# A change to a kernel

A Trainium2 kernel in Tile. Each change is traced through the code before it is run; then its result is given, and at the end why.

## The inputs

From the reference program:

~~~python
D_MODEL = 2048
BATCH = 1
SEQ = 256
DEPTH = 2
MLSTM_HEADS = 4
MLSTM_V_DIM = D_MODEL // (2 * MLSTM_HEADS)
MLSTM_QK_DIM = MLSTM_V_DIM // 2
MLSTM_CHUNK = 64
CONV_WIDTH = 4
HEAD_DIM = 64
ATTN_HEADS = D_MODEL // (2 * HEAD_DIM)
KV_HEADS = 4
WINDOW = 128
ATTN_BLOCK = WINDOW
D_FF = 4 * D_MODEL
NORM_EPS = 1e-6
N_MOD = 6
MLSTM_QK_W = MLSTM_HEADS * MLSTM_QK_DIM
MLSTM_V_W = MLSTM_HEADS * MLSTM_V_DIM
ATTN_Q_W = ATTN_HEADS * HEAD_DIM
ATTN_KV_W = KV_HEADS * HEAD_DIM
D_MIX = MLSTM_V_W + ATTN_Q_W
IN_SIZES = (MLSTM_QK_W, MLSTM_QK_W, MLSTM_V_W, MLSTM_V_W, MLSTM_HEADS, MLSTM_HEADS, ATTN_Q_W, ATTN_KV_W, ATTN_KV_W)
D_IN = sum(IN_SIZES)
N_A_LAYERS = DEPTH // 2
N_B_LAYERS = DEPTH - N_A_LAYERS
S5_WIDTH = D_MODEL
S5_GROUP = 16
S5_GROUPS = S5_WIDTH // S5_GROUP
S5_STATE = 64
DT_MIN = 1e-3
DT_MAX = 1e-1
FOX_HEAD_DIM = 128
FOX_HEADS = D_MODEL // FOX_HEAD_DIM
FOX_WIDTH = FOX_HEADS * FOX_HEAD_DIM
Q_BLOCK = 128
RMS_EPS = 1e-6
NEG_INF = -1e30
def setup_inputs(seed=0):
    out = dict(first_inputs(seed))
    for name, value in second_inputs(seed + 1).items():
        if name != "x":
            out[name + "_2"] = value
    return out
def setup_inputs(seed=0):
    import zlib
    import numpy as np
    out = dict(_drawn_inputs(seed))
    spreads = {}
    factors = {'conv_b': 8.0,
     'b_i': 8.0,
     'g_mlstm_head': 3.274,
     'norm_post_2': 3.005,
     's5_a_re_2': 8.0,
     's5_b_glu_2': 8.0,
     'kv_norm_2': 4.75}
    for name, (base, spread) in spreads.items():
        noise = np.random.default_rng([zlib.crc32(name.encode()), seed]).standard_normal(out[name].shape)
        drawn = base * np.exp(spread * noise) if base else spread * noise
        out[name] = jnp.asarray(drawn.astype(out[name].dtype))
    for name, factor in factors.items():
        out[name] = (out[name] * factor).astype(out[name].dtype)
    return out
~~~

## The kernel

This version passes the check below. Parts that the changes do not touch are left out, as marked.

~~~python
from collections import deque
from contextlib import ExitStack
import concourse.bass as bass
import concourse.tile as tile
from concourse import mybir
from concourse._compat import with_exitstack
F32 = mybir.dt.float32
F32R = mybir.dt.float32r
AF = mybir.ActivationFunctionType
ALU = mybir.AluOpType
AX = mybir.AxisListType
D = 2048
# ... lines 13 to 25 left out
    if len(shape) == 4:
        return v.rearrange("p (a b c) -> p a b c", b=shape[2], c=shape[3])
    if len(shape) == 5:
        return v.rearrange("p (a b c d) -> p a b c d", b=shape[2], c=shape[3], d=shape[4])
    return v
def flat(a):
    return a.rearrange("p a b -> p (a b)")
class Net:
    def __init__(self, ctx, tc, A, plan):
        self.ctx, self.tc, self.nc, self.A = ctx, tc, tc.nc, A
        self.plan = [it + (j,) for it in plan for j in range(2)]
        pool = lambda name, bufs, **k: ctx.enter_context(tc.tile_pool(name=name, bufs=bufs, **k))
        PS = dict(space=bass.MemoryType.PSUM)
        self.p_const = pool("const", 1)
        self.p_raw = pool("raw", RAW_BUFS)
        self.p_w = pool("w", W_BUFS)
        self.p_slot = pool("slot", N_SLOT)
        self.p_mid = pool("mid", N_MID)
        self.p_tab = pool("tab", 3)
        self.p_st = pool("st", 2)
        self.p_cols = pool("cols", 4)
        self.p_dram = pool("dram", 1, space=bass.MemoryType.DRAM)
        self.ps_g = pool("ps_g", 4, **PS)
        self.ps_m = pool("ps_m", 4, **PS)
        self.yctx = None
        self.y_pool()
        self.ident = self.const("ident", [128, 128])
        self.onesw = self.const_set("onesw", [128, 256], 1.0)
        self.mhalf = self.const_set("mhalf", [128, 16], -0.5)
        self.dma_at = 0
        self.proc_at = 0
        self.raws = deque()
        self.halves = deque()
        self.made = 0
        self.used = 0
        self.slack = 1
        self.later = []
        self.ada_pend = deque()
# ... lines 64 to 69 stand in the diff
            self.yctx.close()
        self.yctx = self.ctx.enter_context(ExitStack())
        self.p_y = self.yctx.enter_context(
            self.tc.tile_pool(name="h" if h else "y", bufs=1 if h else 4, reuse_waits="tile"))
    def const(self, name, shape):
        t = self.p_const.tile(shape, F32, name=name, tag=name)
        self.nc.sync.dma_start(out=t, in_=self.A[name])
        return t
    def const_set(self, name, shape, v):
        t = self.p_const.tile(shape, F32, name=name, tag=name)
        self.nc.gpsimd.memset(t, v)
        return t
    def slot(self, shape, dt=F32, name="s", pool=None):
        n = 1
        for s in shape[1:]:
            n *= s
        assert n <= SLOT, shape
        pool = pool or self.p_slot
        t = pool.tile([128, SLOT], dt, name=name, tag="slot")
        return shaped(t[:, :n], shape)
    def wide(self, name, pool=None):
        ts = [self.slot([128, 1024], name=name, pool=pool) for _ in range(2)]
        return lambda n: ts[n // 2][:, (n % 2) * 512:(n % 2) * 512 + 512]
    def mid(self, w=512, name="mid", shape=None):
        t = self.p_mid.tile([128, 512], F32, name=name, tag="mid")
        return shaped(t[:, :w], shape) if shape else t[:, :w]
    def bank(self, name="pm"):
        return self.ps_m.tile([128, 512], F32, name=name, tag="pm")
    def gbank(self):
        return self.ps_g.tile([128, 512], F32, name="pg", tag="pg")
    def stat(self, w, name):
        return self.p_st.tile([128, w], F32, name=name, tag=name)
    def load_x(self, src=None):
        src = src or self.dx
        self.x = [self.wide("x") for _ in range(2)]
        for t in range(2):
            for h in range(2):
                pair = self.x[t]
# ... lines 108 to 117 left out
            if it[0] == "w" and self.made + 1 > self.used + W_BUFS - self.slack:
                break
            self.load_to(self.proc_at + RAW_BUFS)
            raw = self.raws.popleft()
            if it[0] == "w":
                self.split(raw)
            else:
                self.ada_block(it, raw)
            self.proc_at += 1
        self.load_to(self.proc_at + RAW_BUFS)
    def load_to(self, n):
        while self.dma_at < min(n, len(self.plan)):
            it = self.plan[self.dma_at]
            r = self.p_raw.tile([128, 1024], F32, name="raw", tag="raw")
            j = it[4]
            self.nc.sync.dma_start(out=r, in_=self.A[it[1]][it[2], it[3]][:, j * 1024:(j + 1) * 1024])
            self.raws.append(r)
            self.dma_at += 1
    def split(self, raw):
        nc = self.nc
        wh = self.p_w.tile([128, 1024], F32R, name="wh", tag="wh")
        wl = self.p_w.tile([128, 1024], F32R, name="wl", tag="wl")
        nc.scalar.activation(out=wh, in_=raw, func=AF.Copy)
        nc.vector.tensor_sub(wl, raw, wh.bitcast(F32))
        self.halves.append((wh, wl))
        self.made += 1
    def take(self):
        if not self.halves:
            self.pump()
        return self.halves.popleft()
    def done(self):
        self.tick()
        now, self.later = self.later, []
        for d, fn in now:
            if d <= 0:
                fn()
            else:
                self.later.append((d - 1, fn))
# ... lines 156 to 162 stand in the diff
                    break
                except StopIteration:
                    q.popleft()
    def defer(self, d, fn):
        self.later.append((d, fn))
    def drain(self, q=None):
        q = self.bg if q is None else q
        while q:
            for _ in q.popleft():
                pass
    def ada_setup(self):
        nc = self.nc
        c = self.const("c_col", [128, KT])
        self.bada = self.const("bada_col", [128, 2, 6, KT])
        self.gpre = self.const("gpre_col", [128, 2, 2, KT])
        th = self.stat(KT, "cth")
        nc.scalar.activation(out=th, in_=c, func=AF.Tanh, scale=0.5)
        self.cact = self.p_const.tile([128, KT], F32, name="cact", tag="cact")
        nc.vector.scalar_tensor_tensor(out=self.cact, in0=th, scalar=1.0, in1=c, op0=ALU.add, op1=ALU.mult)
        nc.vector.tensor_scalar(out=self.cact, in0=self.cact, scalar1=0.5, scalar2=None, op0=ALU.mult)
    def ada_block(self, it, raw):
        nc = self.nc
        _, name, n, kb, h = it
        if kb == 0 and h == 0:
            while len(self.ada_pend) >= 2:
                self.ada_run()
            self.ada_acc = self.mid(name="acc")
        acc = self.ada_acc
        for j in range(2):
            s = raw[:, j * 512:(j + 1) * 512]
            i = kb * 4 + h * 2 + j
            c = self.cact[:, i:i + 1]
            if i == 0:
                nc.vector.tensor_scalar(out=acc, in0=s, scalar1=c, scalar2=None, op0=ALU.mult)
            else:
                nc.vector.scalar_tensor_tensor(out=acc, in0=s, scalar=c, in1=acc, op0=ALU.mult, op1=ALU.add)
        if kb == 3 and h == 1:
            self.ada_pend.append((int(name[-1]), n // 4, n % 4, acc))
# ... lines 201 to 209 left out
        ps = self.bank()
# ... lines 211 to 251 left out
    def new_xt(self, n=KT):
        return ([self.slot([128, 4, 256], F32R, name="xh") for _ in range(n // 4)],
                [self.slot([128, 4, 256], F32R, name="xl") for _ in range(n // 4)])
    def modulate(self, src, hi, lo, gain=None, shift=None):
# ... lines 256 to 260 left out
        if shift is None:
            for m in range(4):
                g = gain[:, m:m + 1]
                nc.scalar.activation(out=hi[:, m], in_=src[:, m], func=AF.Copy, scale=g)
# ... lines 265 to 269 left out
        for a in range(0, 4, n):
            f = self.mid(n * w, "hf", [128, n, w])
            for m in range(n):
                g, h = gain[:, a + m:a + m + 1], shift[:, a + m:a + m + 1]
                if m % 2:
                    nc.scalar.activation(out=f[:, m], in_=src[:, a + m], func=AF.Identity, scale=g, bias=h)
# ... lines 276 to 281 left out
        ps = self.bank("tp")
# ... lines 283 to 307 left out
        nc.tensor.matmul(ps, lhsT=x[0][:, s], rhs=wh, start=start, stop=False)
        nc.tensor.matmul(ps, lhsT=x[0][:, s], rhs=wl, start=False, stop=False)
        nc.tensor.matmul(ps, lhsT=x[1][:, s], rhs=wh, start=False, stop=stop)
    def mm_feat(self, ps, x, wh, wl, start, stop):
        nc = self.nc
        nc.tensor.matmul(ps, lhsT=wh, rhs=x[0], start=start, stop=False)
        nc.tensor.matmul(ps, lhsT=wh, rhs=x[1], start=False, stop=False)
        nc.tensor.matmul(ps, lhsT=wl, rhs=x[0], start=False, stop=stop)
    def g_tok(self, xt, kts, head=None, tail=None):
        ps = [self.gbank() for _ in range(2)]
# ... lines 318 to 326 left out
        if head:
            ws = [self.take() for _ in range(a)]
# ... lines 329 to 339 left out
        if tail:
            ws = [self.take() for _ in range(nh - b)]
# ... lines 342 to 348 left out
    def g_feat(self, xt, kts):
        ps = [self.gbank() for _ in range(2)]
# ... lines 351 to 378 left out
        ps = self.gbank()
# ... lines 380 to 404 left out
    def scaled(self, t, r, st):
        sc = []
        for n in range(4):
            v = self.mid(name="sc")
            self.nc.scalar.activation(out=v, in_=self.x[t](n), func=AF.Copy, scale=r)
            sc.append(v)
        st["sc", t] = sc
    def finish(self, st, last, spec, y_of):
# ... lines 413 to 417 left out
        ps = last(tail)
# ... lines 419 to 424 left out
        self.rows_to_xt(lambda b: st["sc", 0][b], xt, 0, 4, spec)
        y_of(1, ps[1])
        self.tile_tail(1, st, spec)
        return xt, lambda: self.rows_to_xt(lambda b: st["sc", 1][b], xt, 1, 4, spec)
    def out_proj(self, xt, kts, gg, spec):
        nc = self.nc
        st = dict(ys=[self.wide("y", self.p_y) for _ in range(2)], ssq=[self.stat(4, f"ossq{t}") for t in range(2)])
# ... lines 432 to 453 left out
    def mlp(self, l, xt, hook, spec):
        nc = self.nc
        st = dict(ys=[self.wide("ya", self.p_y) for _ in range(2)], ssq=[self.stat(4, f"ossq{t}") for t in range(2)])
# ... lines 457 to 496 left out
    def start(self):
        self.load_x(self.A["x"])
        self.dx = self.A["x"]
        self.ada_setup()
        self.mixer_consts()
        self.fox_consts()
        self.s5_consts()
        keep = [self.slot([128, 4, 256], name="xn") for _ in range(4)]
        st = {}
        for t in range(2):
            ss = self.stat(4, f"x2{t}")
            for n in range(4):
                self.square(self.x[t](n), ss[:, n:n + 1])
            s = self.stat(1, "x2s")
            self.nc.vector.tensor_reduce(out=s, in_=ss, axis=AX.X, op=ALU.add)
            self.scaled(t, self.rs(s, D), st)
            self.rows_to_xt(lambda b: st["sc", t][b], None, t, 4, dict(keep=keep))
        xt = self.new_xt()
        key = ("col", 0, 0)
        def built(b):
            c = self.ada_state[key]
            s = slice(b * 4, b * 4 + 4)
            self.modulate(keep[b], xt[0][b], xt[1][b], c[:, 1, s], c[:, 0, s])
        self.on_scale = built
        self.pump()
        self.ada_flush()
        self.on_scale = None
        return xt
    def mixer_consts(self):
        self.mask = self.const("cmask", [128, 128])
        self.sinks = self.p_const.tile([128, 2, 16], F32, name="sinks", tag="sinks")
        self.nc.sync.dma_start(out=self.sinks, in_=self.A["sinks"].to_broadcast([128, 2, 16]))
        self.gbias = self.const("gbias", [64, 2])
        self.convw = self.const("convw", [128, 2, 8, 5])
        self.gattn = self.const("gattn", [128, 2, 8])
    def attn_gen(self, l, qT, kT, va, ha):
        nc = self.nc
        mx = self.p_st.tile([128, 2, 16], F32, name="mx", tag="mx")
        den = self.p_st.tile([128, 2, 16], F32, name="den", tag="den")
        heads = [(8 * m + 4 * e + a, m, a, 64 * e) for m in range(2) for e in range(2) for a in range(4)]
        st, tabs = {}, {}
# ... lines 538 to 544 stand in the diff
            tab = tabs.pop(i)
            ps = self.bank("sc")
            q = qT[m][p0:p0 + 64, j]
            nc.tensor.matmul(ps[:, 0:128], lhsT=q[:, 0:128], rhs=kT[p0:p0 + 64, m, 0:128], start=True, stop=True)
            nc.tensor.matmul(ps[:, 128:384], lhsT=q[:, 128:256], rhs=kT[p0:p0 + 64, m, 0:256], start=True, stop=True)
            s = self.mid(384, "s")
            nc.vector.tensor_tensor_reduce(out=s[:, 0:128], in0=ps[:, 0:128], in1=tab[:, 128:256], scale=1.0,
                                           scalar=NEG, op0=ALU.add, op1=ALU.max, accum_out=mx[:, 0, h:h + 1])
            nc.vector.tensor_tensor_reduce(out=s[:, 128:384], in0=ps[:, 128:384], in1=tab, scale=1.0,
                                           scalar=NEG, op0=ALU.add, op1=ALU.max, accum_out=mx[:, 1, h:h + 1])
            nm = self.stat(2, "nm")
            nc.vector.tensor_scalar(out=nm, in0=mx[:, :, h], scalar1=self.sinks[:, l, h:h + 1],
                                    scalar2=-1.0, op0=ALU.max, op1=ALU.mult)
            nc.scalar.activation(out=s[:, 0:128], in_=s[:, 0:128], func=AF.Exp, bias=nm[:, 0:1],
                                 accum_out=den[:, 0, h:h + 1])
            nc.scalar.activation(out=s[:, 128:384], in_=s[:, 128:384], func=AF.Exp, bias=nm[:, 1:2],
                                 accum_out=den[:, 1, h:h + 1])
            es = self.stat(2, "es")
            nc.scalar.activation(out=es, in_=nm, func=AF.Exp, bias=self.sinks[:, l, h:h + 1])
            nc.vector.tensor_tensor(out=den[:, :, h], in0=den[:, :, h], in1=es, op=ALU.add)
            st[i] = s
        def flip(i):
            s = st.pop(i)
            ps = self.bank("pt")
            for b in range(3):
                nc.tensor.transpose(ps[:, b * 128:(b + 1) * 128], s[:, b * 128:(b + 1) * 128], self.ident)
            pt = self.mid(384, "pt")
            nc.scalar.activation(out=pt, in_=ps[:, 0:384], func=AF.Copy)
            st["p", i] = pt
        def pv(i):
            h = heads[i][0]
            pt = st.pop(("p", i))
            if i % 4 == 0:
                st["o"] = self.bank("o")
            o = st["o"]
            e = i % 4
            c = slice(h // 4 * 64, h // 4 * 64 + 64)
            nc.tensor.matmul(o[:, e * 64:e * 64 + 64], lhsT=pt[:, 0:128], rhs=va[:, 0, c], start=True, stop=True)
# ... lines 583 to 605 left out
    def ha_gen(self, l, ha, axt):
        nc = self.nc
        scs = []
        for t in range(2):
# ... lines 610 to 616 left out
            sc = []
            for i in range(2):
                v = self.mid(name="sc")
                nc.scalar.activation(out=v, in_=ha[t][:, i * 512:(i + 1) * 512], func=AF.Copy, scale=r)
                sc.append(v)
            scs.append(sc)
            if t == 1:
                self.rows_to_xt(lambda b: scs[0][b], axt, 0, 2, dict(gain=self.gattn[:, l]))
            yield
        yield
        self.rows_to_xt(lambda b: scs[1][b], axt, 1, 2, dict(gain=self.gattn[:, l]))
        yield
    def gate_gen(self, l, pg, out):
        nc = self.nc
        gt = [self.slot([128, 4, 256], name="gate") for _ in range(2)]
        R = lambda i, p=0: gt[i // 4][p:p + 32, i % 4]
        f = R(0, 32)
        nc.scalar.activation(out=f, in_=pg[32:64, 0:256], func=AF.Identity, bias=self.gbias[32:64, l:l + 1])
        nc.scalar.activation(out=R(1), in_=pg[0:32, 0:256], func=AF.Identity, bias=self.gbias[0:32, l:l + 1])
        yield
        a = R(2, 32)
        nc.vector.scalar_tensor_tensor(out=a, in0=f, scalar=-1.0, in1=f, op0=ALU.mult, op1=ALU.max)
        nc.scalar.activation(out=a, in_=a, func=AF.Exp, scale=-1.0)
        nc.scalar.activation(out=a, in_=a, func=AF.Ln, bias=1.0)
        yield
        one = self.onesw[0:32, :]
        nc.vector.scalar_tensor_tensor(out=a, in0=f, scalar=0.0, in1=a, op0=ALU.min, op1=ALU.subtract)
        nc.vector.tensor_copy(R(3), a)
        nc.vector.tensor_tensor_scan(out=R(4), data0=one, data1=R(3), initial=0.0, op0=ALU.mult, op1=ALU.add)
        nc.vector.tensor_tensor(out=R(1), in0=R(1), in1=R(4), op=ALU.subtract)
        nc.vector.tensor_tensor_scan(out=R(5), data0=one, data1=R(1), initial=0.0, op0=ALU.mult, op1=ALU.max)
        nc.vector.tensor_tensor(out=R(6), in0=R(4), in1=R(5), op=ALU.add)
        negu = self.p_st.tile([32, 256], F32, name="negu", tag="negu", bufs=1)
        nc.vector.tensor_scalar(out=negu, in0=R(5), scalar1=-1.0, scalar2=None, op0=ALU.mult)
        nc.scalar.activation(out=R(7), in_=R(6), func=AF.Exp, scale=-1.0)
        yield
        yield
        ps = self.bank("gt")
        for t in range(2):
            for i, r in enumerate((1, 7)):
                nc.tensor.transpose(ps[:, (t * 2 + i) * 32:(t * 2 + i) * 32 + 32], R(r)[:, t * 128:(t + 1) * 128],
                                    self.ident[0:32, 0:32])
        cols = self.p_st.tile([128, 2, 2, 32], F32, name="gcol", tag="gcol")
        nc.vector.tensor_copy(cols.rearrange("p a b c -> p (a b c)"), ps[:, 0:128])
# ... lines 661 to 667 stand in the diff
            for e in range(2):
# ... lines 669 to 678 stand in the diff
                                           op0=ALU.add, op1=ALU.mult)
    def mlstm_gen(self, qk, vm, gs, num, sc):
        nc = self.nc
        cols, negu = gs["cols"], gs["negu"]
        st = {}
        def stage_a(h):
            psA, psB = self.bank("sA"), self.bank("sB")
            q, k = qk[0][:, h], qk[1][:, h]
            nc.tensor.matmul(psA[:, 0:256], lhsT=k[:, 0:128], rhs=q, start=True, stop=True)
            nc.tensor.matmul(psA[:, 256:384], lhsT=k[:, 128:256], rhs=q[:, 128:256], start=True, stop=True)
            for o, r in ((0, 0), (128, 128), (256, 128)):
                nc.tensor.matmul(psB[:, o:o + 128], lhsT=self.ident[0:32, h:h + 1].to_broadcast([32, 128]),
                                 rhs=negu[:, r:r + 128], start=True, stop=(o == 128))
                if o != 128:
                    nc.tensor.matmul(psB[:, o:o + 128], lhsT=self.ident, rhs=self.mask, start=False, stop=True)
            e = self.mid(384, "e")
            nc.scalar.activation(out=e[:, 0:256], in_=psB[:, 0:256], func=AF.Exp, bias=cols[:, 0, 0, h:h + 1])
            nc.scalar.activation(out=e[:, 256:384], in_=psB[:, 256:384], func=AF.Exp, bias=cols[:, 1, 0, h:h + 1])
            pt = self.mid(384, "mp")
            nc.vector.scalar_tensor_tensor(out=pt, in0=psA[:, 0:384], scalar=0.25 * 128.0 ** -0.5, in1=e,
                                           op0=ALU.mult, op1=ALU.mult)
            st[h] = pt
        def stage_b(h):
            pt = st.pop(h)
            for t in range(2):
                pn = self.bank("pn")
                if t == 0:
                    nc.tensor.matmul(pn[:, 0:257], lhsT=pt[:, 0:128], rhs=vm[0][:, h], start=True, stop=True)
                else:
                    nc.tensor.matmul(pn[:, 0:257], lhsT=pt[:, 128:256], rhs=vm[0][:, h], start=True, stop=False)
                    nc.tensor.matmul(pn[:, 0:257], lhsT=pt[:, 256:384], rhs=vm[1][:, h], start=False, stop=True)
                nc.scalar.activation(out=num[t][:, h], in_=pn[:, 0:257], func=AF.Copy)
                self.square(pn[:, 0:256], sc[:, 0, t, h:h + 1])
        for i in range(6):
            if i >= 2:
                stage_b(i - 2)
            if i < 4:
                stage_a(i)
            if i in (1, 2, 3, 5):
                yield
        a, b = sc[:, 1], sc[:, 2]
        for t in range(2):
            d = num[t][:, :, 256]
# ... lines 722 to 724 left out
        nc.vector.tensor_tensor(out=a, in0=sc[:, 0], in1=b, op=ALU.mult)
# ... lines 726 to 730 left out
    def hm_gen(self, l, c, ps, gh, num, sc, hxt):
        nc = self.nc
        th = []
        for t in range(2):
            v = self.mid(name="th")
            nc.scalar.activation(out=v, in_=ps[t], func=AF.Tanh, scale=0.5)
            nc.vector.scalar_tensor_tensor(out=v, in0=v, scalar=1.0, in1=gh, op0=ALU.add, op1=ALU.mult)
            th.append(v)
        yield
        for t in range(2):
            for h in range(2):
                o = th[t][:, h * 256:h * 256 + 256]
                nc.vector.scalar_tensor_tensor(out=o, in0=num[t][:, 2 * c + h, 0:256],
                                               scalar=sc[:, 2, t, 2 * c + h:2 * c + h + 1], in1=o,
                                               op0=ALU.mult, op1=ALU.mult)
        yield
        for t in range(2):
            self.put(hxt, c, t, self.flip4(self.quads(th[t])), {})
        yield
    def mixer(self, l, xt, hook, spec):
        nc = self.nc
        vm = [self.slot([128, 4, 257], name="vm") for _ in range(2)]
        def v_out(c, ps):
            for t in range(2):
                nc.scalar.activation(out=vm[t][:, 2 * c:2 * c + 2, 0:256],
                                     in_=ps[t].rearrange("p (h d) -> p h d", d=256), func=AF.Copy)
        for t in range(2):
            nc.gpsimd.memset(vm[t][:, :, 256:257], 1.0)
        v_out(0, self.g_tok(xt, range(KT), head=hook))
        pf, pt = self.g_mixed(xt)
        kva = self.slot([128, 4, 256], name="kva")
        kT, va = kva[:, 0:2], kva[:, 2:4]
        nc.scalar.activation(out=flat(kT), in_=pf, func=AF.Copy)
        nc.vector.tensor_copy(flat(va), pt)
        ha = [self.slot([128, 1024], name="ha", pool=self.p_y) for _ in range(2)]
        qT = {}
        for m in range(2):
            ps = self.g_feat(xt, range(KT))
            qT[m] = self.slot([128, 4, 256], name="qT")
            for b in range(2):
                nc.scalar.activation(out=flat(qT[m][:, b * 2:b * 2 + 2]), in_=ps[b], func=AF.Copy, scale=0.125)
            if m == 0:
# ... lines 773 to 797 stand in the diff
    def sincos(self, th, sn, cs, w):
        nc = self.nc
        TT, TS, ST = nc.vector.tensor_tensor, nc.vector.tensor_scalar, nc.vector.scalar_tensor_tensor
        t = [self.mid(w, "sct") for _ in range(3)]
        k, y2, p = t
        big = 12582912.0
        TS(out=k, in0=th, scalar1=0.15915494309189535, scalar2=big, op0=ALU.mult, op1=ALU.add)
        TS(out=k, in0=k, scalar1=big, scalar2=None, op0=ALU.subtract)
        for c in (6.28125, 0.0019353071693331003, 1.0253131677018246e-11):
            ST(out=th, in0=k, scalar=-c, in1=th, op0=ALU.mult, op1=ALU.add)
        TS(out=th, in0=th, scalar1=0.5, scalar2=None, op0=ALU.mult)
        TT(out=y2, in0=th, in1=th, op=ALU.mult)
        yield
        f = 1.0
        co = [1.0]
        for n in range(1, 16):
            f *= n
            co.append(1.0 / f)
        TS(out=p, in0=y2, scalar1=-co[15], scalar2=None, op0=ALU.mult)
        for n in (13, 11, 9, 7, 5, 3):
            sg = 1.0 if (n // 2) % 2 == 0 else -1.0
            ST(out=p, in0=p, scalar=sg * co[n], in1=y2, op0=ALU.add, op1=ALU.mult)
        ST(out=p, in0=p, scalar=1.0, in1=th, op0=ALU.add, op1=ALU.mult)
        yield
        TS(out=k, in0=y2, scalar1=-co[14], scalar2=None, op0=ALU.mult)
        for n in (12, 10, 8, 6, 4, 2):
            sg = 1.0 if (n // 2) % 2 == 0 else -1.0
            ST(out=k, in0=k, scalar=sg * co[n], in1=y2, op0=ALU.add, op1=ALU.mult)
        TS(out=k, in0=k, scalar1=1.0, scalar2=None, op0=ALU.add)
        ST(out=sn, in0=p, scalar=2.0, in1=k, op0=ALU.mult, op1=ALU.mult)
        ST(out=cs, in0=p, scalar=-2.0, in1=p, op0=ALU.mult, op1=ALU.mult)
        TS(out=cs, in0=cs, scalar1=1.0, scalar2=None, op0=ALU.add)
        yield
    def s5_consts(self):
        self.gs5 = self.const("gs5", [128, KT])
        self.dcol = self.const("dcol", [128, 32])
        self.i16 = self.const("i16", [128, 16])
        self.bglu = self.const("bglu", [128, KT])
# ... lines 836 to 842 left out
    def s5_tables(self):
# ... lines 844 to 860 left out
        A = self.p_st.tile([128, 2, 128], F32, name="abar", tag="abar", bufs=1)
# ... lines 862 to 911 left out
        def kstage(qq, ct, bb, cn):
            pk = [self.bank("kk") for _ in range(2)]
# ... lines 914 to 938 left out
        pend = deque()
        zr = None
        for qq in range(18):
            if qq < 16:
                fetch(qq + 1)
                cb = cbs.pop(qq)
# ... lines 945 to 961 left out
            if qq < 16:
# ... lines 963 to 969 left out
                nc.vector.tensor_copy(cn[:, 0], cb[:, 0, 0])
                TS(out=cn[:, 1], in0=cb[:, 0, 1], scalar1=-1.0, scalar2=None, op0=ALU.mult)
                cc = [co[:, r, 64 + qq * 4:64 + qq * 4 + 4].unsqueeze(2).to_broadcast([128, 4, 16]) for r in range(2)]
                g4 = lambda a: a.rearrange("p (g c) -> p g c", c=16)
                t64 = g4(tm[:, 0:64])
                TT(out=g4(bb[:, 0, 0:64]), in0=g4(cb[:, 1, 0]), in1=cc[0], op=ALU.mult)
                TT(out=t64, in0=g4(cb[:, 1, 1]), in1=cc[1], op=ALU.mult)
                TT(out=bb[:, 0, 0:64], in0=bb[:, 0, 0:64], in1=tm[:, 0:64], op=ALU.subtract)
                TT(out=g4(bb[:, 1, 0:64]), in0=g4(cb[:, 1, 0]), in1=cc[1], op=ALU.mult)
                TT(out=t64, in0=g4(cb[:, 1, 1]), in1=cc[0], op=ALU.mult)
                TT(out=bb[:, 1, 0:64], in0=bb[:, 1, 0:64], in1=tm[:, 0:64], op=ALU.add)
                pend.append((qq, ct, bb, cn))
            yield
        ebs = {}
        def fetch2(b):
            if b < 16:
                et = self.slot([128, 8, 2, 64], name="et")
                bt = self.slot([128, 8, 2, 64], name="bt")
                for j in range(8):
                    nc.gpsimd.dma_start(out=et[j * 16:j * 16 + 16].rearrange("p g r s -> p (g r s)"),
                                        in_=self.d_e[j:j + 1, b * 1024:b * 1024 + 1024].to_broadcast([16, 1024]))
                nc.gpsimd.dma_start(out=bt.rearrange("p g r s -> p (g r s)"), in_=self.A["s5b1"][b])
                ebs[b] = (et, bt)
        fetch2(0)
        yield
        for b in range(16):
            et, bt = ebs.pop(b)
            t = [self.mid(512, "tb", [128, 8, 64]) for _ in range(2)]
            E_ = [et[:, :, r] for r in range(2)]
            B_ = [bt[:, :, r] for r in range(2)]
            o = self.slot([128, 8, 2, 64], name="ob")
            TT(out=o[:, :, 0], in0=B_[0], in1=E_[0], op=ALU.mult)
            TT(out=t[0], in0=B_[1], in1=E_[1], op=ALU.mult)
            TT(out=o[:, :, 0], in0=o[:, :, 0], in1=t[0], op=ALU.subtract)
            yield
            TT(out=o[:, :, 1], in0=B_[0], in1=E_[1], op=ALU.mult)
            TT(out=t[1], in0=B_[1], in1=E_[0], op=ALU.mult)
# ... lines 1007 to 1013 stand in the diff
        ug = self.slot([128, 8, 128], name="ug")
        for t in range(2):
            for qa in range(4):
                nc.gpsimd.dma_start(out=ug[qa * 32 + t * 16:qa * 32 + t * 16 + 16],
                                    in_=us[t][:, qa * 128:qa * 128 + 128])
        tabs = {}
        def fetch(kind, i):
            b = self.slot([128, 8, 128], name="tz" if kind else "bp")
            if kind == 0:
                nc.sync.dma_start(out=b.rearrange("p a b -> p (a b)"), in_=self.d_b[c * 4 + i])
            else:
                g0 = (c * 8 + i * 2) * 4
                for j in range(8):
                    src = self.d_z[g0 * 16:g0 * 16 + 128].rearrange("(g c) m -> c g m", c=16)[:, :, 16 * j:16 * j + 128]
                    nc.sync.dma_start(out=b[j * 16:j * 16 + 16], in_=src)
            tabs[kind, i] = b
        yield
        fetch(0, 0)
        uo = self.slot([128, 8, 8, 16], name="uo")
        nc.scalar.activation(out=uo, in_=ug.rearrange("p j (q c) -> p q j c", c=16), func=AF.Copy)
        yield
        fetch(0, 1)
        U = self.slot([128, 8, 128], name="U")
        for h in range(2):
            ps = self.flip4([uo[:, h * 4 + i].rearrange("p j c -> p (j c)") for i in range(4)])
            nc.scalar.activation(out=U[:, h * 4:h * 4 + 4], in_=ps, func=AF.Copy)
        fetch(0, 2)
        yield
        sx = self.slot([128, 4, 2, 2, 64], name="sx")
        def product(ps, kind, h):
            for i in range(4):
                w = tabs[kind, h * 2 + i // 2]
                for qa in range(4):
                    nc.tensor.matmul(ps[qa * 32:qa * 32 + 32, i * 128:i * 128 + 128],
                                     lhsT=U[:, h * 4 + i, qa * 32:qa * 32 + 32], rhs=w[:, (i % 2) * 4 + qa],
                                     start=True, stop=True)
        for h in range(2):
# ... lines 1051 to 1090 left out
    def s5_out(self, H, Y, yT):
        nc = self.nc
        TT, TS, ST = nc.vector.tensor_tensor, nc.vector.tensor_scalar, nc.vector.scalar_tensor_tensor
        tabs = {}
        def fetch(i):
            if i < 16:
                b = self.slot([128, 2, 4, 128], name="cp")
                nc.sync.dma_start(out=b.rearrange("p r g m -> p (r g m)"), in_=self.d_c[i])
                tabs[i] = b
# ... lines 1100 to 1102 left out
        def flips(c):
            yT[c] = self.slot([128, 4, 256], name="yT")
            g = yg.pop(c)
            for jb in range(2):
                ps = self.flip4([g[:, 7 - (jb * 4 + i)] for i in range(4)])
                nc.scalar.activation(
                    out=yT[c].rearrange("p f (n j) -> p j f n", j=8)[:, jb * 4:jb * 4 + 4],
                    in_=ps.rearrange("p j (f n) -> p j f n", f=4), func=AF.Copy, scale=0.5)
        for c in range(4):
            yg[c] = self.slot([128, 8, 128], name="yg")
            for h in range(2):
                ct = [tabs.pop(c * 4 + h * 2 + i) for i in range(2)]
                ph = [self.bank("yh") for _ in range(2)]
# ... lines 1116 to 1136 left out
                nc.scalar.activation(out=s, in_=s, func=AF.Tanh, scale=0.7978845608028654)
# ... lines 1138 to 1145 left out
    def s5(self, xt, hook, spec):
# ... lines 1147 to 1151 left out
        for c in range(4):
            ps = self.g_tok(xt, range(KT), head=hook if c == 0 else None)
            us = []
            for t in range(2):
                u = self.mid(512, "u")
                nc.scalar.activation(out=u, in_=ps[t], func=AF.Copy)
                us.append(u)
            self.bg.append(self.s5_in(c, us, H, Y))
        for c in range(4):
            if c == 0:
                self.bg.append(self.s5_scan(H))
                self.bg.append(self.s5_out(H, Y, yT))
            ps = self.g_feat(xt, range(KT))
            z = self.slot([128, 4, 256], name="zs")
            for b in range(2):
                th = self.mid(name="th")
                nc.scalar.activation(out=th, in_=ps[b], func=AF.Tanh, scale=0.5)
                nc.vector.scalar_tensor_tensor(out=flat(z[:, b * 2:b * 2 + 2]), in0=th, scalar=1.0, in1=ps[b],
                                               op0=ALU.add, op1=ALU.mult)
            zs.append(z)
        self.drain()
# ... lines 1173 to 1179 left out
        for n in range(4):
            ps = self.g_feat(yt, range(KT))
            for b in range(2):
                th = self.mid(name="th")
                for m in range(2):
                    k = n * 4 + b * 2 + m
                    nc.scalar.activation(out=th[:, m * 256:m * 256 + 256], in_=ps[b][:, m * 256:m * 256 + 256],
                                         func=AF.Tanh, scale=0.5, bias=self.bglu[:, k:k + 1])
# ... lines 1188 to 1191 left out
                nc.scalar.activation(out=hi, in_=f, func=AF.Copy, scale=0.25)
# ... lines 1193 to 1205 left out
    def fox_gate(self, pg, out):
        nc = self.nc
        w = [self.mid(256, "fg") for _ in range(3)]
        f, a, c = (v[0:32] for v in w)
        nc.scalar.activation(out=f, in_=pg[0:32, 0:256], func=AF.Identity, bias=self.kvbf[:, 0:1])
        nc.vector.scalar_tensor_tensor(out=a, in0=f, scalar=-1.0, in1=f, op0=ALU.mult, op1=ALU.max)
        yield
        nc.scalar.activation(out=a, in_=a, func=AF.Exp, scale=-1.0)
        nc.scalar.activation(out=a, in_=a, func=AF.Ln, bias=1.0)
# ... lines 1215 to 1222 left out
        ps = self.bank("fc")
# ... lines 1224 to 1229 left out
    def fox_attn(self, qT, kT, v, o, gs):
# ... lines 1231 to 1233 left out
        def rows(p):
            if p < 8:
                nb[p] = self.mid(512, "nb")
                for e in range(2):
                    nc.sync.dma_start(out=nb[p][:, e * 256:e * 256 + 256],
                                      in_=gs["ncum"][2 * p + e:2 * p + e + 1].to_broadcast([128, 256]))
        def scores(h):
# ... lines 1241 to 1249 left out
            if h % 2:
                nb.pop(h // 2)
# ... lines 1252 to 1254 left out
            nc.vector.tensor_tensor_reduce(out=b[:, 0:128], in0=ps[:, 0:128], in1=b[:, 0:128], scale=1.0, scalar=NEG,
                                           op0=ALU.add, op1=ALU.max, accum_out=mx[:, 0:1])
            nc.vector.tensor_tensor_reduce(out=b[:, 128:384], in0=ps[:, 128:384], in1=b[:, 128:384], scale=1.0,
                                           scalar=NEG, op0=ALU.add, op1=ALU.max, accum_out=mx[:, 1:2])
            cc = gs["ccol"][:, :, h]
# ... lines 1260 to 1262 left out
            nc.scalar.activation(out=b[:, 0:128], in_=b[:, 0:128], func=AF.Exp, bias=mx[:, 0:1], accum_out=den[:, 0:1])
            nc.scalar.activation(out=b[:, 128:384], in_=b[:, 128:384], func=AF.Exp, bias=mx[:, 1:2],
# ... lines 1265 to 1268 left out
        def flip(h):
            b = st.pop(h)
# ... lines 1271 to 1276 left out
        def pv(h):
            g, e = h // 4, h % 4
            pt = st.pop(("p", h))
# ... lines 1280 to 1304 left out
    def fox(self, xt, hook, keep):
        nc = self.nc
        kT, v, qT = [], [], {}
        for c in range(4):
# ... lines 1309 to 1312 left out
            v.append(w)
        pg = self.g_gate(xt)
        gs = {}
        self.bg.append(self.fox_gate(pg, gs))
        xq = self.new_xt()
        for c in range(4):
# ... lines 1319 to 1327 left out
            kT.append(k)
        o = [self.wide("fo") for _ in range(2)]
        for c in range(4):
            ps = self.g_feat(xq, range(KT))
            q = self.slot([128, 4, 256], name="fq")
            for b in range(2):
                nc.scalar.activation(out=flat(q[:, b * 2:b * 2 + 2]), in_=ps[b], func=AF.Copy, scale=128.0 ** -0.5)
            qT[c] = q
            if c == 0:
                self.bg.append(self.fox_attn(qT, kT, v, o, gs))
        oxt = self.new_xt()
        def z_gen(c, ps):
            w = []
            for t in range(2):
                th = self.mid(name="th")
                nc.scalar.activation(out=th, in_=ps[t], func=AF.Tanh, scale=0.5)
                nc.vector.scalar_tensor_tensor(out=th, in0=th, scalar=1.0, in1=ps[t], op0=ALU.add, op1=ALU.mult)
                w.append(th)
# ... lines 1346 to 1352 left out
        for c in range(4):
            ps = self.g_tok(xq, range(KT))
            self.bg.append(z_gen(c, ps))
        self.drain()
        gg = self.row_gain("npost", 1)
        self.out_proj(oxt, range(KT), gg, None)
def chunk(name, n, kbs):
    return [("w", name, n, kb) for kb in kbs]
def spread(ws, ads):
    out, ads, acc = [], list(ads), 0.0
    r = len(ads) / len(ws)
    for w in ws:
        acc += r
        while acc >= 1 and ads:
            out.append(ads.pop(0))
            acc -= 1
        out.append(w)
    return out + ads
def ada_items(l, vecs):
    return [("a", f"w_ada{l}", v * 4 + j, kb) for v in vecs for j in range(4) for kb in range(4)]
def mixer_items(l):
    it = []
    for n in range(9):
        if n == 4:
            it += [("w", f"w_gate{l}", 0, 0)]
        it += chunk(f"w_in{l}", n, range(4))
    for n in range(4):
        it += chunk(f"w_out{l}", n, (2, 3, 0, 1))
    return it
def mlp_items(l):
    it = []
    for g in range(8):
        for c in range(2):
            it += chunk(f"w_up{l}", 2 * g + c, range(4))
        for n in range(4):
            it += chunk(f"w_down{l}", n, (2 * g, 2 * g + 1))
    return it
def plan():
    p = [("a", "w_ada0", v * 4 + j, kb) for j in range(4) for v in range(2) for kb in range(4)]
    m = mixer_items(0)
    p += spread(m[:-4], ada_items(0, (2, 3, 4))) + m[-4:]
    m = mlp_items(0)
    p += spread(m[:-12], ada_items(1, (0, 1)) + ada_items(0, (5,)) + ada_items(1, (3, 4))) + m[-12:]
# ... lines 1396 to 1402 stand in the diff
        p += chunk("w_glu", n, range(4))
    for n in range(4):
        p += chunk("w_s5out", n, range(4))
    for n in range(4, 8):
        p += chunk("w_kv", n, range(4))
    p += [("w", "w_kvgate", 0, 0)]
    for n in range(4):
        p += chunk("w_kv", n, range(4))
    for n in range(8):
        p += chunk("w_fin", n, range(4))
    for n in range(4):
        p += chunk("w_fout", n, range(4))
    return p
@with_exitstack
def tile_net(ctx, tc, A, out):
    ctx.enter_context(tc.manual_schedule())
    net = Net(ctx, tc, A, plan())
    net.out = out
    xt = net.start()
    hook = None
    for l in range(2):
        xt, hook = net.mixer(l, xt, hook, lambda: net.cols(l, 1))
        if l == 1:
            net.side.append(net.s5_tables())
        xt, hook = net.mlp(l, xt, hook, (lambda: net.cols(1, 0)) if l == 0 else (lambda: dict(gain=net.gs5)))
        net.drain(net.side)
    keep = []
    def fox_spec():
        keep.extend(net.slot([128, 4, 256], name="xn") for _ in range(4))
        return dict(gain=net.gfox[:, 0], keep=keep)
    xt, hook = net.s5(xt, hook, fox_spec)
    net.fox(xt, hook, keep)
def _blocks(np, w):
    k, n = w.shape
    return np.ascontiguousarray(
        w.reshape(k // 512, 4, 128, n // 512, 512).transpose(3, 0, 2, 1, 4)).reshape(n // 512, k // 512, 128, 2048)
def _cols(np, v):
    a = v.reshape(v.shape[:-1] + (v.shape[-1] // 128, 128))
    return np.ascontiguousarray(np.moveaxis(a, -1, 0))
def layout(np, i):
    f = lambda n: np.asarray(i[n])
    A = {}
# ... lines 1445 to 1458 left out
    A["alibi"] = np.where(ok[None], -sl[:, None, None] * dist[None], NEG).astype(np.float32)
# ... lines 1460 to 1514 left out
    A = {n[3:]: nc.dram_tensor(n, a.shape, mybir.dt.from_np(a.dtype), kind="ExternalInput").ap()
         for n, a in arrays.items()}
# ... lines 1517 to 1521 left out
~~~

## The check

Each version is built for the chip and then run in the instruction-level simulator with its race detector on. The run must end, and the outputs must be finite and agree with the reference within bounds. A version can fail by a data race, a semaphore race, a deadlock, NaN or inf, wrong values, a read of memory that it has not written, or a refusal by the build. The simulator fills memory that was never written with NaN and refuses most reads of bytes that still belong to an earlier tile. Tile gives a tile its slot at its first write; tiles of one tag take their slots in the order in which the code first writes them, while other ready work may be reordered; a deadlock over slots is found when the kernel is built. The race detector takes semaphore waits and drains, with what follows from them, as order. Queue order serves between TensorE's matmuls and transposes, except in the row-tile case below; on another engine it does not order a compute instruction's write after an earlier compute instruction's read, whatever the distance. It also counts as data races, when nothing orders them, two engines on one PSUM bank and 32-partition quadrant, reads included; two matmuls from different row tiles of one tiling mode into one bank and quadrant; and two Pool instructions in which different Q7 cores both read or both write the same 16 partitions, the cores being counted from each operand's start partition. A wait on an engine's compute instruction covers its earlier compute instructions. Most reads of SBUF or PSUM bytes last written under another tensor's name are refused, padding included.

## Change 1, to the kernel above

~~~diff
--- before.py
+++ after.py
@@ -64,6 +64,7 @@
         self.ada_state = {}
         self.bg = deque()
         self.side = deque()
+        self.lanes = [self.bg, self.side]
         self.on_scale = None
     def y_pool(self, h=False):
         if self.yctx is not None:
@@ -156,7 +157,7 @@
         self.used += 1
         self.pump()
     def tick(self):
-        for q in (self.bg, self.side):
+        for q in self.lanes:
             while q:
                 try:
                     next(q[0])
@@ -538,7 +539,7 @@
         def table(i):
             if i < 16:
                 tabs[i] = self.p_tab.tile([128, 256], F32, name="tab", tag="tab")
-                nc.sync.dma_start(out=tabs[i], in_=self.A["alibi"][heads[i][0]])
+                nc.gpsimd.dma_start(out=tabs[i], in_=self.A["alibi"][heads[i][0]])
         def scores(i):
             h, m, j, p0 = heads[i]
             table(i + 2)
@@ -661,7 +662,7 @@
         out["cols"] = cols
         out["negu"] = negu
         yield
-    def conv(self, l, ps, ft0, qk):
+    def conv_gen(self, l, ps, ft0, qk):
         nc = self.nc
         for b in range(2):
             acc = self.mid(name="cv")
@@ -669,10 +670,11 @@
                 w = self.convw[:, l, ft0 + b * 2 + e]
                 x = ps[b][:, e * 256:e * 256 + 256]
                 a = acc[:, e * 256:e * 256 + 256]
-                nc.vector.tensor_scalar(out=a, in0=x, scalar1=w[:, 3:4], scalar2=w[:, 4:5], op0=ALU.mult, op1=ALU.add)
+                nc.scalar.activation(out=a, in_=x, func=AF.Identity, scale=w[:, 3:4], bias=w[:, 4:5])
                 for sh in (1, 2, 3):
                     nc.vector.scalar_tensor_tensor(out=a[:, sh:], in0=x[:, 0:256 - sh], scalar=w[:, 3 - sh:4 - sh],
                                                    in1=a[:, sh:], op0=ALU.mult, op1=ALU.add)
+                yield
             th = self.mid(name="th")
             nc.scalar.activation(out=th, in_=acc, func=AF.Tanh, scale=0.5)
             nc.vector.scalar_tensor_tensor(out=flat(qk[:, b * 2:b * 2 + 2]), in0=th, scalar=1.0, in1=acc,
@@ -773,25 +775,29 @@
                 self.bg.append(self.attn_gen(l, qT, kT, va, ha))
         pg = self.g_gate(xt)
         gs = {}
-        self.bg.appendleft(self.gate_gen(l, pg, gs))
+        lane = deque()
+        self.lanes.append(lane)
+        lane.append(self.gate_gen(l, pg, gs))
         axt = self.new_xt(8)
         self.bg.append(self.ha_gen(l, ha, axt))
         qk = [self.slot([128, 4, 256], name="qk") for _ in range(2)]
         for c in range(2):
             ps = self.g_feat(xt, range(KT))
-            self.conv(l, ps, c * 4, qk[c])
+            lane.append(self.conv_gen(l, ps, c * 4, qk[c]))
         v_out(1, self.g_tok(xt, range(KT)))
         num = [self.slot([128, 4, 257], name="num", pool=self.p_y) for _ in range(2)]
         sc = self.p_st.tile([128, 3, 2, 4], F32, name="msc", tag="msc")
-        self.bg.append(self.mlstm_gen(qk, vm, gs, num, sc))
+        lane.append(self.mlstm_gen(qk, vm, gs, num, sc))
         hxt = self.new_xt(8)
         for c in range(2):
             gh = self.mid(name="gh")
             nc.gpsimd.dma_start(out=gh, in_=self.A["ghead"][l, c:c + 1].to_broadcast([128, 512]))
             nc.vector.tensor_scalar(out=gh, in0=gh, scalar1=0.5, scalar2=None, op0=ALU.mult)
             ps = self.g_tok(xt, range(KT))
-            self.bg.append(self.hm_gen(l, c, ps, gh, num, sc, hxt))
+            lane.append(self.hm_gen(l, c, ps, gh, num, sc, hxt))
         self.drain()
+        self.drain(lane)
+        self.lanes.remove(lane)
         self.ada_flush()
         oxt = (hxt[0] + axt[0], hxt[1] + axt[1])
         return self.out_proj(oxt, list(range(8, 16)) + list(range(8)), self.ada_state[("gg", l, 2)], spec)
@@ -1007,7 +1013,7 @@
             TT(out=o[:, :, 1], in0=o[:, :, 1], in1=t[1], op=ALU.add)
             nc.gpsimd.dma_start(out=self.d_b[b], in_=o.rearrange("p g r s -> p (g r s)"))
             fetch2(b + 1)
-            for _ in range(5):
+            for _ in range(4):
                 yield
     def s5_in(self, c, us, H, Y):
         nc = self.nc
@@ -1396,7 +1402,7 @@
     m = mixer_items(1)
     p += spread(m[:-4], ada_items(1, (2,))) + m[-4:]
     m = mlp_items(1)
-    p += spread(m[:64], ada_items(1, (5,))) + m[64:]
+    p += m[:88] + spread(m[88:116], ada_items(1, (5,))) + m[116:]
     for n in range(8):
         p += chunk("w_s5in", n, range(4))
     for n in range(4):
~~~

### Trace

**Step 1. The diff in order.**
- `__init__`: new list `self.lanes = [self.bg, self.side]`, two deques.
- `tick`: iterates `self.lanes` instead of the fixed pair.
- `attn_gen.table`: the `alibi` load into tag "tab" (3 bufs) moves from the sync queue to the gpsimd queue.
- `conv` becomes `conv_gen`: the first tap moves to ScalarE, reading the `ps_g` banks, and there is one yield per `e`. It holds one "mid" tile `acc` and two gbanks over yields.
- `mixer`: a local deque `lane` holds gate, two convs, mlstm and two hm generators. It is drained after `bg`, then `self.lanes.remove(lane)`.
- `s5_tables`: 5 yields instead of 6 per block.
- `plan`: the 16 `w_ada1` items of vector 5 move into `m[88:116]`.

**Step 2. The table load on gpsimd.** `self.p_tab.tile([128, 256], F32...)` is loaded from a [128, 256] slice, F32 to F32. A plain DMA is legal from Pool. Could a Pool wait close a cycle? The load of tab i+3 waits on VectorE reads of tab i, which `scores(i)` emits earlier than `table` of that later index. Of the other Pool work here, the `gh` load and the `vm` memset are not waited on by that earlier VectorE read. Every edge points backward in code order, so this hunk adds no cycle.

**Step 3. The conv's first tap.** `activation(out=a, in_=x, func=AF.Identity, scale=w[:, 3:4], bias=w[:, 4:5])` takes a PSUM input and two [128,1] SBUF scalars. ScalarE may read PSUM, and `modulate` uses the same operand form. The result is x*w3+w4, the same as before. Do ScalarE at e=1 and VectorE at e=0 meet in bank `ps[b]`? The columns differ but the bank is the same, and the Trainium skill's PSUM page counts even two reads as a collision. Both accesses name one tile `ps[b]`, and Tile serializes same-bank pairs of two engines within a tensor. ScalarE therefore waits for the three taps of e=0. The RAW on `a` orders tap 0 before tap 1. Closed.

**Step 4. Gbank lifetimes in the first mixer (l=0).** `ps_g` has 4 banks. A weight half is [128,1024], two K tiles of 512 columns, so a 16-tile product takes 8 halves and gives about 8 ticks. `gate_gen` has 5 yields. It begins with the gate product behind it and ends by tick 6 of `g_feat` c=0, leaving `lane` empty. conv 0 is appended after that product. In `g_feat` c=1 it yields on ticks 1 to 4 and ends on tick 5. Its banks are then free before `v_out`'s `g_tok` asks for two more. conv 1 ends likewise within `v_out`'s ticks. mlstm follows, and `qk` and `gs["cols"]` are complete because the lane is in order. hm 0 reads its two banks at the latest in the drain, with only one further pair taken by c=1. Four banks suffice.

**Step 5. Other pools at l=0.** `num` is two of four `p_y` slots beside `ha`. In `ps_m`, attention holds "o" for four heads while more than four other banks are taken, so slots come from those free, not from a strict ring. mlstm, gate and hm banks are each consumed before a yield, leaving three usable. Could "mid" run out? `N_MID` stands in lines left out, so no sum can be formed.

**Step 6. The end of the first mixer.** The lines are `self.drain()`, `self.drain(lane)`, `self.lanes.remove(lane)`. After the first, `self.bg` is an empty deque. After the second, `lane` is an empty deque. Python's `list.remove` takes out the first element that is equal, and deques compare by content. The list is `[bg, side, lane]`, and its element 0, `bg`, is empty, so `bg == lane` is true. The element removed is `bg`, not `lane`. After l=0, `self.lanes` is `[side, lane0]`. No printed line puts `bg` back.

**Step 7. The second mixer (l=1).** `self.lanes` becomes `[side, lane0, lane1]`. attn_gen and ha_gen sit in `bg` untouched by ticks and run only in `self.drain()`. They read `qT`, `kva` and `ha`, which just stay live longer. At the end `remove` compares `side` first. `s5_tables` is appended only after this mixer, and the earlier `net.drain(net.side)` left it empty, so `side` goes too and `[lane0, lane1]` remains. From here `tick` advances nothing at all. `s5_tables` runs whole in `net.drain(net.side)`, and that alone keeps values right.

**Step 8. s5 without ticks.** Four `s5_in` generators wait in `bg` with two "u" mids each, 8 held, plus `th` in the z loop. `self.drain()` comes after all eight products. Whether 8 plus the rest fits `N_MID` is not shown. This may already stall, but the printed lines do not decide it.

**Step 9. fox without ticks.** `pg = self.g_gate(xt)` is read first inside `fox_gate`, which waits in `bg`, so one of four gbanks stays held. Then the last loop is `ps = self.g_tok(xq, range(KT))`, `self.bg.append(z_gen(c, ps))`. `z_gen` is the reader of `ps[t]` (`activation(out=th, in_=ps[t], func=AF.Tanh...)`), and it is emitted only by the `self.drain()` after the loop.
- c=0: `g_tok` takes 2 banks, so 3 are held.
- c=1: it needs 2 more and only 1 is free.
- c=2 and c=3: 4 more are needed; even without `pg`, c=2 would find all 4 held.

Could ScalarE run ahead to the late readers and free a bank? Its queue carries first the `wh` copies of `split` for the remaining weight halves. Those need `w` slots released by matmuls of the same blocked products, since `pump` bounds production by `W_BUFS`. Matmul waits on bank, bank waits on ScalarE reader, reader stands behind `wh` copies, and copies wait on matmuls. That is a closed cycle, not a slow spot.

**Step 10. Remaining hunks.** The mlp list has 8*(8+8)=128 items, so `m[88:116]` is 28 items and the 16 ada items fit. Every weight stays in order. One yield fewer in `s5_tables` changes no data.

**Step 11. Weighing.** Values are not altered on any path that completes. The certain fault is the removal by equality, which stops `bg` after the first mixer and leaves PSUM banks whose readers come after the writers that need them. The slot pressure in s5 would have the same form if it came first. The forecast is that the build finds a deadlock over slots.

Verdict before the run: it deadlocks (chance of passing: 4 in 100).

### Result

The version deadlocked.

~~~text
DeadlockException: Deadlock detected!
Tile wh_31615 (needed by I-31617, InstActivation from kernel.py::141) is waiting for a slot of tag 'wh' (without tag= or offset=, a tile's tag is its name) of pool 'w' (bufs=7); all of that tag's slots are held by wh_31487, wh_31505, wh_31523, wh_31541, wh_31559, wh_31577, wh_31597.
Tile pg_31584 (needed by I-31591, InstMatmult from kernel.py::309) is waiting for a slot of tag 'pg' (without tag= or offset=, a tile's tag is its name) of pool 'ps_g' (bufs=4); all of that tag's slots are held by pg_29364, pg_31437, pg_31438, pg_31583.
Tile raw_31619 (needed by I-31620, InstDMACopy from kernel.py::134) is waiting for a slot of tag 'raw' (without tag= or offset=, a tile's tag is its name) of pool 'raw' (bufs=5); all of that tag's slots are held by raw_31527, raw_31545, raw_31563, raw_31581, raw_31601.
If the tiles on a line above must be live at the same time, raise bufs= for their tag or give some of them another tag.
  line 1524, in kernel: with tile.TileContext(nc) as tc:
~~~

## Trying a fix

Steps 6 and 9 found it: pg_29364 is the gate bank, pg_31437 and pg_31438 the c=0 pair, pg_31583 half of c=1; pg_31584 waits, as do wh_31615 behind seven halves and raw_31619 behind five. The repair must remove `lane` by position, keeping `bg` and `side`.

~~~diff
--- before.py
+++ after.py
@@ -798,5 +798,5 @@
         self.drain()
         self.drain(lane)
-        self.lanes.remove(lane)
+        self.lanes.pop()
         self.ada_flush()
         oxt = (hxt[0] + axt[0], hxt[1] + axt[1])
~~~

`lane` is appended last and nothing printed adds to `self.lanes` before its drain, so `pop()` takes exactly it. Ticks then advance `bg` and `side` again, so `fox_gate` and each `z_gen` read their banks during the products. The second mixer repeats the first one's pattern, which raised no slot complaint. The remaining risk is "mid" or "slot" pressure in the second MLP, with five yields per block and the later ada items, where the pool counts are not printed. Chance of passing: 83 in 100.

The patched version passed the check.

The run confirms that a removal by position closes the slot deadlock; the patched version was not run on a chip. The patch cures the fault and gives up nothing of the change, and no hunk was tested alone. One wording is false: "each `z_gen` read their banks during the products". The one for c=3 is appended after the last `g_tok`, so it runs in `self.drain()`, when no further pair is wanted in that loop. "Must remove `lane` by position" is too strict as well: a removal by identity would also keep `bg` and `side`. The names given to the held banks are read from the order of their numbers and from the count of four, since the message names no loop and parts of `g_gate`, `g_tok` and `z_gen` are left out.

## Why change 1 failed

`list.remove` takes out the first element that compares equal, and two empty deques are equal whichever objects they are. The rule comes from Python's semantics, on which the code relies. Before the change `tick` walked the fixed pair `(self.bg, self.side)`, from which nothing could be removed, and the mixer's generators went into `bg` itself. `self.lanes.pop()` goes by position, so it takes the lane just appended.

On a chip. The build stops while the instructions are being ordered, so no program exists and nothing reaches a chip.

The trace in hindsight. Steps 6 and 9 decided it, and they hold: the equality removal, which already takes `bg` away after the first mixer, and the count of gate bank and c=0 pair against four banks. Step 7 holds too, but the loss of `side` that it adds is not needed for this deadlock. Steps 5 and 8 left the "mid" count open, because the value of `N_MID` is not printed. The message names no "mid" tile, and its stop comes at what is likely the last `fox` loop, so step 8's pressure was not what stopped the build. The patched version steps the `s5_in` generators on ticks again, and it passed.

To carry over. When a change registers a queue in a list and later calls `remove` on it, check whether an earlier element can compare equal at that moment, as two drained deques do. Then check which PSUM banks or other slots wait on readers held in the queue that was dropped.
